# A change to a kernel

A Trainium2 kernel in Tile. Each change is traced through the code before it is run; then its result is given, and at the end why.

## The inputs

From the reference program:

~~~python
D_MODEL = 2048
BATCH = 1
SEQ = 512
DEPTH = 1
DEC_BATCH = 8
DEC_SEQ = 1
PAST_LEN = 2048
PAGE_SIZE = 128
N_META = 16
HG_WIDTH = D_MODEL // 2
AT_WIDTH = D_MODEL - HG_WIDTH
HG_DK = 128
HG_DV = 128
HG_HEADS = HG_WIDTH // HG_DV
HG_KW = HG_HEADS * HG_DK
AT_DQK = 64
AT_DV = 2 * AT_DQK
AT_HEADS = AT_WIDTH // AT_DV
AT_QKW = AT_HEADS * 2 * AT_DQK
N_BUCKETS = 32
MAX_DISTANCE = 128
MAX_EXACT = N_BUCKETS // 2
CHUNK = 64
Q_BLOCK = 128
RMS_EPS = 1e-6
NEG_INF = -1e30
PROJ_WIDTHS = [HG_KW, HG_KW, HG_WIDTH, HG_WIDTH, AT_QKW, AT_QKW, AT_WIDTH, AT_WIDTH]
D_IN = sum(PROJ_WIDTHS)
SPLIT_OFFSETS = [int(v) for v in np.cumsum(PROJ_WIDTHS)[:-1]]
kernel_name = "hymba_hgrn2_diffattn_decode_step"
_drawn_inputs = setup_inputs
def setup_inputs(seed: int = 0) -> dict:
    key = jax.random.key(seed)
    ks = jax.random.split(key, 16)
    n_pages = PAST_LEN // PAGE_SIZE
    n_phys = (5 * DEC_BATCH * n_pages + 3) // 4
    perm = jax.random.permutation(ks[5], n_phys)[:DEC_BATCH * n_pages]
    page_table = perm.reshape(DEC_BATCH, n_pages).astype(jnp.int32)
    f32 = jnp.float32
    return {
        "x_prompt": jax.random.normal(ks[0], (BATCH, SEQ, D_MODEL), f32),
        "x_sample": jax.random.normal(ks[1], (DEC_BATCH, DEC_SEQ, D_MODEL), f32),
        "cache_k": jax.random.normal(ks[2], (DEPTH, n_phys, PAGE_SIZE, AT_HEADS, 2 * AT_DQK), f32),
        "cache_v": jax.random.normal(ks[3], (DEPTH, n_phys, PAGE_SIZE, AT_HEADS, AT_DV), f32),
        "state_hgrn": 0.3 * jax.random.normal(ks[4], (DEPTH, DEC_BATCH, HG_HEADS, HG_DK, HG_DV), f32),
        "page_table": page_table,
        "meta_tokens": jax.random.normal(ks[6], (N_META, D_MODEL), f32),
        "rel_bias": 0.1 * jax.random.normal(ks[7], (N_BUCKETS, AT_HEADS), f32),
        "hgrn_lb": 0.1 * jax.random.normal(ks[8], (DEPTH + 1, HG_KW), f32),
        "norm_g": 1.0 + 0.02 * jax.random.normal(ks[9], (DEPTH, D_MODEL), f32),
        "w_in": jax.random.normal(ks[10], (DEPTH, D_MODEL, D_IN), f32) * D_MODEL ** -0.5,
        "hgrn_norm_g": 1.0 + 0.02 * jax.random.normal(ks[11], (DEPTH, HG_DV), f32),
        "diff_norm_g": 1.0 + 0.02 * jax.random.normal(ks[12], (DEPTH, AT_DV), f32),
        "diff_lambda": 0.1 * jax.random.normal(ks[13], (DEPTH, 4, AT_DQK), f32),
        "w_out": jax.random.normal(ks[14], (DEPTH, D_MODEL, D_MODEL), f32) * D_MODEL ** -0.5,
        "final_norm_g": 1.0 + 0.02 * jax.random.normal(ks[15], (D_MODEL,), f32),
    }
def setup_inputs(seed=0):
    import zlib
    import numpy as np
    out = dict(_drawn_inputs(seed))
    spreads = {}
    factors = {'rel_bias': 2.863,
     'hgrn_norm_g': 6.319,
     'diff_norm_g': 8.0,
     'diff_lambda': 8.0,
     'final_norm_g': 2.722}
    for name, (base, spread) in spreads.items():
        noise = np.random.default_rng([zlib.crc32(name.encode()), seed]).standard_normal(out[name].shape)
        drawn = base * np.exp(spread * noise) if base else spread * noise
        out[name] = __import__('jax').numpy.asarray(drawn.astype(out[name].dtype))
    for name, factor in factors.items():
        out[name] = (out[name] * factor).astype(out[name].dtype)
    return out
~~~

## The kernel

This version passes the check below. Parts that the changes do not touch are left out, as marked.

~~~python
import math
from contextlib import ExitStack
import numpy as np
import concourse.bass as bass
import concourse.tile as tile
from concourse import mybir
from concourse._compat import with_exitstack
F32 = mybir.dt.float32
F32R = mybir.dt.float32r
U32 = mybir.dt.uint32
I32 = mybir.dt.int32
AF = mybir.ActivationFunctionType
ALU = mybir.AluOpType
AX = mybir.AxisListType
P = 128
D = 2048
KC = D // P
SEQ = 512
NS = 8
NM = 16
CK = NM + SEQ + NS
CQ = SEQ + NS
S0 = SEQ
K0 = NM + SEQ
NKEY = NM + SEQ
H = 8
NPG = 16
NPHYS = 160
CHUNK = 64
EPS = 1e-6
NEG = -1e30
LAM_INIT = 0.8 - 0.6 * math.exp(-0.3 * 0)
W = 656
def rel_bucket(n):
    n = np.maximum(n, 0)
    nl = np.maximum(n, 16).astype(np.float32)
    large = 16 + (np.log(nl / np.float32(16)) / np.float32(math.log(128 / 16)) * np.float32(16)).astype(np.int32)
    return np.where(n < 16, n, np.minimum(large, 31))
def shape_constants():
    ident = np.eye(P, dtype=np.float32)
# ... lines 41 to 56 left out
OF = W
NOH = W + 3 * P
class Clock:
    LATENCY = 0.15
    def __init__(self):
        self.now = dict.fromkeys(("pe", "dve", "act", "pool", "dma"), 0.0)
        self.written, self.read = {}, {}
        self.rings = {}
    def __getitem__(self, e):
        return self.now[e]
    def tile(self, t, tag, bufs):
        ring = self.rings.setdefault(tag, [])
        name = t.tensor.name
        if len(ring) == bufs:
            old = ring.pop(0)
            self.read[name] = max(self.read.get(old, (0.0, ""))[0], self.written.get(old, (0.0, ""))[0]), ""
        ring.append(name)
        return t
    def issue(self, e, cost, outs, ins):
        start = self.now[e]
        for table, aps in ((self.written, ins + outs), (self.read, outs)):
            for ap in aps:
                t, by = table.get(ap.tensor.name, (0.0, e))
                if by != e:
                    start = max(start, t + self.LATENCY)
        self.now[e] = end = start + cost
        for ap in ins:
            n = ap.tensor.name
            self.read[n] = max(self.read.get(n, (0.0, "")), (end, e))
        for ap in outs:
            self.written[ap.tensor.name] = end, e
    def arrive(self, ap, mb):
        start = max(self.now["dma"], self.now["pe"], self.now["dve"])
        self.now["dma"] = start + mb * 3.0
        self.written[ap.tensor.name] = self.now["dma"] + 2.0, "dma"
class Counted:
    def __init__(self, eng, clock, name):
        self.eng, self.clock, self.name = eng, clock, name
    def __getattr__(self, op):
        f = getattr(self.eng, op)
        def call(*a, **k):
            r = f(*a, **k)
            aps = [x for x in a if hasattr(x, "free_size")]
            outs = [x for x in (k.get("out"), k.get("accum_out")) if x is not None]
            if "out" not in k:
                outs.append(aps.pop(0))
            ins = aps + [x for n, x in k.items() if hasattr(x, "free_size") and n not in ("out", "accum_out")]
            n = (ins[0] if op == "tensor_reduce" else outs[-1] if "out" not in k else outs[0]).free_size()
            if self.name == "pe":
                t = 0.11 if op == "transpose" else n / 2400 + 0.004 if ap_dtype(ins[0]) == F32R else 0.2 if n == 1 else max(0.11, n / 600)
            elif self.name == "dve":
                t = 0.065 + n / 960 + (0.06 if op in ("scalar_tensor_tensor", "tensor_tensor_reduce") else 0)
            elif self.name == "act":
                t = 0.07 + n / 1200
            else:
                t = n / 410
            self.clock.issue(self.name, t, outs, ins)
            return r
        return call
def ap_dtype(ap):
    return ap.dtype
@with_exitstack
def layer_kernel(ctx: ExitStack, tc: tile.TileContext, A):
    nc = tc.nc
    PSUM = bass.MemoryType.PSUM
    cp = ctx.enter_context(tc.tile_pool(name="const", bufs=1))
    big = ctx.enter_context(tc.tile_pool(name="big", bufs=1))
    wp = ctx.enter_context(tc.tile_pool(name="wp", bufs=2))
    mp = ctx.enter_context(tc.tile_pool(name="mp", bufs=1))
    sm = ctx.enter_context(tc.tile_pool(name="sm", bufs=2))
    psd = ctx.enter_context(tc.tile_pool(name="psd", bufs=3, space=PSUM))
    pst = ctx.enter_context(tc.tile_pool(name="pst", bufs=2, space=PSUM))
    pss = ctx.enter_context(tc.tile_pool(name="pss", bufs=2, space=PSUM))
    psv = ctx.enter_context(tc.tile_pool(name="psv", bufs=1, space=PSUM))
    dr = ctx.enter_context(tc.tile_pool(name="dr", bufs=1, space=bass.MemoryType.DRAM))
    clock = Clock()
    V, G, T = Counted(nc.vector, clock, "dve"), Counted(nc.gpsimd, clock, "pool"), Counted(nc.tensor, clock, "pe")
    load, store = nc.sync.dma_start, nc.scalar.dma_start
    EXPLN = "natural_log_exp_and_others"
    table = [None]
    def expln():
        if table[0] != EXPLN:
            nc.scalar.preload_act_table_set(EXPLN)
            table[0] = EXPLN
            clock.now["act"] += 1.3
    class Act(Counted):
        def activation(self, out, in_, func, **k):
            if func in (AF.Exp, AF.Ln):
                expln()
            elif func in (AF.Silu, AF.Sigmoid):
                if table[0] != func:
                    clock.now["act"] += 1.3
                table[0] = func
            return Counted.__getattr__(self, "activation")(out, in_, func, **k)
    S = Act(nc.scalar, clock, "act")
    expln()
    def tp(name):
        return clock.tile(pst.tile([P, 512], F32, name=name, tag="tp"), "tp", 2)
    def sc(name):
        return clock.tile(pss.tile([P, 512], F32, name=name, tag="sc"), "sc", 2)
    pre = ctx.enter_context(ExitStack())
    hw = pre.enter_context(tc.tile_pool(name="pre", bufs=1))
    ident = cp.tile([P, P], F32, name="ident")
    load(out=ident, in_=A["cst"][:, 0:P])
    xn = [P, P, P, P, NM + NS]
    xs = [None] * 5
    def load_x(j):
        xs[j] = hw.tile([P, D], F32, name=f"x{j}", tag=f"L{j % 4}")
        load(out=xs[j], in_=A["x_prompt"][0, j * P:(j + 1) * P, :])
    grow = hw.tile([1, D], F32, name="grow", tag="grow")
    store(out=grow, in_=A["norm_g"])
    rowg = hw.tile([KC, P], F32, name="rowg", tag="rowg")
    store(out=rowg, in_=A["norm_g"][0].rearrange("(k p) -> k p", p=P))
    xs4 = hw.tile([NM + NS, D], F32, name="x4", tag="L3")
    xs[4] = xs4
    load(out=xs4[0:NM, :], in_=A["meta_tokens"])
    load(out=xs4[NM:NM + NS, :], in_=A["x_sample"][:, 0, :])
    load_x(0)
    load_x(1)
    ones = cp.tile([P, P], F32, name="ones")
    G.memset(ones, 1.0)
    eps = cp.tile([P, 1], F32, name="eps")
    G.memset(eps, EPS)
    gB = hw.tile([P, D], F32, name="gB", tag="gB")
    warm = psv.tile([P, 512], F32, name="warm", tag="pv")
    def keep_warm(n):
        for _ in range(n):
            T.matmul(warm[:, :P], ones, ones, start=True, stop=True)
    GK = 4
    NPB = 6
    NG = KC // GK
    LEAD = 3
    def win(o):
        return A["w_in"][0, :, o * P:(o + 1) * P]
    HQ, HF, HI, HG, AQ, AK, AV, AG = (8 * i for i in range(8))
    blocks = []
    MID = NM + SEQ // 2
# ... lines 194 to 208 left out
    NIN = len(blocks)
    LASTP = ((0, 256), (256, CQ))
    for n in range(KC):
        blocks.append((f"o{n}", A["w_out"][0, :, n * P:(n + 1) * P], ((0, 256), (256, CQ)) if n < KC - 1 else LASTP))
    NB = len(blocks)
    raws, parts, psums = {}, {}, {}
    def load_raw(i):
        b, z = divmod(i, 2)
        if b < NB:
            raws[i] = wp.tile([P, KC // 2, P], F32, name="raw", tag="raw", bufs=3)
            clock.arrive(raws[i], 0.5)
            (store if i > 2 else load)(out=raws[i], in_=blocks[b][1][z * D // 2:(z + 1) * D // 2, :].rearrange("(k p) n -> p k n", p=P))
    def split(u):
        if u >= NB * NG:
            return
        b, g = divmod(u, NG)
        i, z = divmod(u, NG // 2)
        raw = raws[i][:, z * GK:(z + 1) * GK, :]
        hi = clock.tile(wp.tile([P, GK, P], F32R, name="hi", tag="hi", bufs=4), "hi", 4)
        lo = clock.tile(wp.tile([P, GK, P], F32R, name="lo", tag="lo", bufs=4), "lo", 4)
        S.copy(hi, raw)
        (V if lo_on_dve(b, g) else G).tensor_tensor(lo, raw, hi.bitcast(F32), op=ALU.subtract)
        parts[u] = (hi, lo)
        if z == 0 and i:
            load_raw(i + 2)
    def lo_on_dve(b, g):
        return True
    def group(u, mh, ml, only=None):
        b, g = divmod(u, NG)
        halves = blocks[b][2]
        keep = only is not None and only < len(halves) - 1
        if b not in psums:
            psums[b] = [clock.tile(psd.tile([P, c1 - c0], F32, name="ps", tag="ps"), "ps", 3) for c0, c1 in halves]
        hi, lo = parts[u] if keep else parts.pop(u)
        for z, ((c0, c1), ps) in enumerate(zip(halves, psums[b])):
            if only not in (None, z):
                continue
            for kk in range(GK):
                k = g * GK + kk
                T.matmul(ps, hi[:, kk, :], mh[g][:, kk, c0:c1], start=k == 0, stop=False)
                T.matmul(ps, hi[:, kk, :], ml[g][:, kk, c0:c1], start=False, stop=False)
            for kk in range(GK):
                k = g * GK + kk
                T.matmul(ps, lo[:, kk, :], mh[g][:, kk, c0:c1], start=False, stop=k == KC - 1)
    load_raw(0)
    xh = [big.tile([P, GK, CK], F32R, name=f"xh{g}", tag=f"xh{g}") for g in range(NG)]
    xl = [big.tile([P, GK, CK], F32R, name=f"xl{g}", tag=f"xl{g}") for g in range(NG)]
    junk = mp.tile([P, D], mybir.dt.bfloat16, name="junk", tag="aq")
    turn = [0]
    stats = {}
    def norm_stat(j):
        n = xn[j]
        ss = stats[j] = sm.tile([P, 1], F32, name="ss", bufs=5)
        S.activation(junk[:n], xs[j][:n], AF.Square, accum_out=ss[:n])
        S.activation(ss[:n], ss[:n], AF.Ln, scale=1.0 / D, bias=eps[:n])
        S.activation(ss[:n], ss[:n], AF.Exp, scale=-0.5)
    def norm_scale(j, q):
        cs = slice(q * 512, (q + 1) * 512)
        V.scalar_tensor_tensor(xs[j][:, cs], xs[j][:, cs], stats[j], gB[:, cs], op0=ALU.mult, op1=ALU.mult)
    def to_columns(j, g):
        turn[0] += 1
        t = (tp if turn[0] % 2 else sc)("t_x")
        for kk in range(GK):
            T.transpose(t[:, kk * P:(kk + 1) * P], xs[j][:, (g * GK + kk) * P:(g * GK + kk + 1) * P], ident)
        t3 = t.rearrange("p (k c) -> p k c", c=P)
        cs = slice(NM + j * P, NM + (j + 1) * P)
        S.copy(xh[g][:, :, cs], t3)
        V.tensor_tensor(xl[g][:, :, cs], t3, xh[g][:, :, cs].bitcast(F32), op=ALU.subtract)
# ... lines 277 to 287 left out
    tg = psd.tile([P, 512], F32, name="t_gx", tag="ps")
    T.transpose(tg[:, 0:KC], rowg, ident[:KC, :KC])
    gx = hw.tile([P, KC], F32, name="gx", tag="gx")
# ... lines 291 to 293 left out
    t = psd.tile([P, 512], F32, name="t_xs", tag="ps")
# ... lines 295 to 306 left out
    x24 = hw.tile([P, KC, 24], F32, name="x24", tag="x24")
    V.tensor_tensor(x24, t[:, :KC * 24].rearrange("p (k c) -> p k c", c=24), gx.unsqueeze(2).to_broadcast([P, KC, 24]), op=ALU.mult)
    def small_columns(g):
        for c0, c1, s0, s1 in ((0, NM, 0, NM), (K0, CK, NM, NM + NS)):
            xv = x24[:, g * GK:(g + 1) * GK, s0:s1]
            G.tensor_copy(xh[g][:, :, c0:c1], xv)
            G.tensor_tensor(xl[g][:, :, c0:c1], xv, xh[g][:, :, c0:c1].bitcast(F32), op=ALU.subtract)
# ... lines 314 to 358 left out
    rows = hw.tile([18, P], F32, name="rows", tag="rows")
    load(out=rows[0:16, :], in_=A["hgrn_lb"].rearrange("r (h p) -> (r h) p", p=P))
    load(out=rows[16:17, :], in_=A["hgrn_norm_g"])
    load(out=rows[17:18, :], in_=A["diff_norm_g"])
    oh = hw.tile([33, NOH], F32, name="oh", tag="oh")
    load(out=oh, in_=A["oh"])
    relb = hw.tile([33, H], F32, name="relb", tag="relb")
    V.memset(relb[32:33, :], NEG)
    load(out=relb[0:32, :], in_=A["rel_bias"])
    dl = hw.tile([P, 256], F32, name="dl", tag="dl")
    load(out=dl, in_=A["diff_lambda"].rearrange("a b c -> a (b c)").to_broadcast([P, 256]))
    ptab = cp.tile([1, P], I32, name="ptab")
    load(out=ptab, in_=A["page_table"].rearrange("(o s) p -> o (s p)", o=1))
    cst = cp.tile([P, P + CK], F32, name="cst")
    load(out=cst, in_=A["cst"][:, P:])
    pairm = cst[:, 0:P].bitcast(U32)
    scanm = cst[:, P:P + CK]
    dp = hw.tile([P, 2, 64], F32, name="dp", tag="dp")
    dlv = dl.rearrange("p (a b c) -> p a b c", a=2, b=2)
    nlam = cp.tile([P, 1], F32, name="nlam")
    lb = cp.tile([P, H], F32, name="lb")
    lb1 = cp.tile([P, H], F32, name="lb1")
    bm = cp.tile([P, 3, H], F32, name="bm")
    bdec = cp.tile([P, NPG, 2 * H], F32, name="bdec")
    b_far, b_near, b_new = bm[:, 0, :], bm[:, 1, :], bm[:, 2, :]
    rowd = dr.tile([H, W], F32, name="rowd")
    skew = dr.tile([H, P * W], F32, name="skew")
    gat = cp.tile([P, 1], F32, name="gat")
    cols = cp.tile([P, 18], F32, name="cols")
    ghg = cols[:, 16:17]
    def small_constants():
# ... lines 390 to 394 left out
        dsum = sm.tile([P, 2], F32, name="dsum", bufs=1)
        V.tensor_reduce(dsum, dp, axis=AX.X, op=ALU.add)
        lbm = sm.tile([P, H], F32, name="lbm", bufs=1)
        lbe = sm.tile([P, 2, H], F32, name="lbe", bufs=1)
        lbr = cols[:, 0:16].rearrange("p (r h) -> p r h", r=2)
        V.tensor_tensor(lbm, lbr[:, 0, :], lbr[:, 1, :], op=ALU.max)
        V.tensor_tensor(lbe, lbr, lbm.unsqueeze(1).to_broadcast([P, 2, H]), op=ALU.subtract)
# ... lines 402 to 404 left out
        brow = hw.tile([H, W], F32, name="brow", tag="brow")
# ... lines 406 to 432 left out
    aq = mp.tile([P, H, CQ], F32, name="aq")
    ak = [None] * H
    hgm = [None] * H
    akS = cp.tile([P, NS, H], F32, name="akS")
    avS = cp.tile([P, NS, H], F32, name="avS")
    oSa = cp.tile([P, NS, H], F32, name="oSa")
    oSh = cp.tile([P, H, NS], F32, name="oSh")
    wnew = cp.tile([P, NS, H], F32, name="wnew")
    snew = cp.tile([P, NS, H, 2], F32, name="snew")
    gSh = cp.tile([P, H, NS], F32, name="gSh")
    gSa = cp.tile([P, H, NS], F32, name="gSa")
    amask = [cp.tile([P, P], F32, name=f"am{i}") for i in range(2)]
    ktail = [cp.tile([P, 2 * NM], F32, name=f"kt{i}") for i in range(2)]
    for a in amask + ktail:
        G.memset(a, 0.0)
    slot = [0]
    flags = {}
    threads = []
    pages = []
    def flag(name):
        flags[name] = slot[0]
    def spawn(gen, *after, first=False):
        threads.insert(0 if first else len(threads), [gen, list(after), 0])
    def step_threads():
        ran = False
        for th in list(threads):
            if th[2] > slot[0] or any(flags.get(f, slot[0]) >= slot[0] for f in th[1]):
                continue
            ran = True
            try:
                w = next(th[0])
                th[2] = slot[0] + (w if isinstance(w, int) else 1)
                th[1] = [] if w is None or isinstance(w, int) else [w] if isinstance(w, str) else list(w)
            except StopIteration:
                threads.remove(th)
        return ran
    LATE, SOON = (3.0, 1.5, 4.0, 4.0), 0.0
    def fill():
        ph = 0 if "av0" not in flags else 1 if "attn7" not in flags else 2 if "hgrn7" not in flags else 3
        while clock["dve"] < clock["pe"] + LATE[ph]:
            i = done[0]
            if i < len(loaded) and clock.written[loaded[i].tensor.name][0] > clock["pe"] + SOON:
                break
            if not page_step():
                break
    def later(slots, **k):
        def gen():
            yield slots
            store(**k)
        spawn(gen())
    qd = dr.tile([NS, H * P], F32, name="qd")
    hvd = [dr.tile([NS, P], F32, name=f"hvd{h}") for h in range(H)]
    ck = A["cache_k"][0].rearrange("g t h d -> g t (h d)")
    cv = A["cache_v"][0].rearrange("g t h d -> g t (h d)")
    scs, qbs, ws, accs = {}, {}, {}, {}
    AHEAD = NPB - 1
    KA = 3
    steps = [("k", s, g) for s in range(KA) for g in range(NPG)]
    for s in range(NS):
        ks = [("k", s + KA, g) for g in range(NPG)] if s + KA < NS else []
        vs = [("v", s, g) for g in range(NPG)]
        if s:
            steps += ks[:2] + [x for i in range(NPG) for x in vs[i:i + 1] + ks[i + 2:i + 3]]
        else:
            steps += vs[:2] + [x for i in range(NPG) for x in ks[i:i + 1] + vs[i + 2:i + 3]]
    loaded = []
    done = [0]
    def load_pages(upto):
        while len(loaded) < min(upto, len(steps)):
            kind, s, g = steps[len(loaded)]
            i = s * NPG + g
            t = pg.tile([P, H * P], F32, name="pgt", tag="pg", bufs=NPB)
            r = nc.sync.value_load(ptab[0:1, i:i + 1], min_val=0, max_val=NPHYS - 1)
            load(out=t, in_=(ck if kind == "k" else cv)[bass.ds(r, 1), :, :].rearrange("o t c -> (o t) c"))
            loaded.append(t)
            clock.arrive(t, 0.5)
    half = [0]
    def load_q(s):
        if s < NS:
            qbs[s] = pg.tile([P, H * P], F32, name="qb", tag="acc" if s == 1 else "qb")
            clock.arrive(qbs[s], 0.5)
            load(out=qbs[s], in_=qd[s:s + 1, :].to_broadcast([P, H * P]))
    def page_step():
        i = done[0]
        if i >= len(steps):
            return False
        kind, s, g = steps[i]
        z = half[0]
        if z == 0:
            if kind == "k" and (flags.get("q", slot[0]) >= slot[0] or g == 0 and s >= KA and f"w{s - KA}" not in flags):
                return False
            if kind == "v" and (f"w{s}" not in flags or g == 0 and s and flags.get(f"pv{s - 1}", slot[0]) >= slot[0]):
                return False
            load_pages(i + 1)
            if g == 0 and kind == "k":
                scs[s] = sm.tile([P, NPG + 1, 2 * H], F32, name="scd", bufs=KA)
            elif g == 0:
                accs[s] = pg.tile([P, H, P], F32, name="acc", tag="acc")
        pt = loaded[i]
        if kind == "k":
            if z == 0:
                V.tensor_tensor(pt, pt, qbs[s], op=ALU.mult)
            else:
                V.tensor_reduce(scs[s][:, g, :], pt.rearrange("p (a d) -> p a d", d=64), axis=AX.X, op=ALU.add)
        else:
            acc, w = accs[s], ws[s]
            vt = pt.rearrange("p (h d) -> p h d", d=P)
            for h in range(z * H // 2, (z + 1) * H // 2):
                if g == 0:
                    V.tensor_scalar(acc[:, h, :], vt[:, h, :], w[:, g, h:h + 1], None, op0=ALU.mult)
                else:
                    V.scalar_tensor_tensor(acc[:, h, :], vt[:, h, :], w[:, g, h:h + 1], acc[:, h, :], op0=ALU.mult, op1=ALU.add)
        half[0] = 1 - z
        if z:
            if g == NPG - 1:
                if kind == "k":
                    if s != 1:
                        load_q(s + 1 if s else 2)
                    spawn(softmax_dec(s), "snew", *([f"w{s - 1}"] if s else []))
                else:
                    spawn(pv_end(s))
            done[0] += 1
            load_pages(i + 1 + AHEAD)
        return True
    def softmax_dec(s):
        sco = scs[s]
        scp = sco[:, 0:NPG, :]
        V.tensor_tensor(scp, scp, bdec, op=ALU.add)
        V.tensor_copy(sco[:, NPG, :], snew[:, s].rearrange("p h c -> p (h c)"))
        mx = sm.tile([P, 2 * H], F32, name="mx", bufs=1)
        V.tensor_reduce(mx, sco.rearrange("p g a -> p a g"), axis=AX.X, op=ALU.max)
        yield 2
        t = tp("t_mx")
        T.transpose(t[:2 * H, :P], mx, ident)
        m16 = sm.tile([2 * H, 1], F32, name="m16", bufs=1)
        V.tensor_reduce(m16, t[:2 * H, :P], axis=AX.X, op=ALU.max)
        yield 2
        t2 = tp("t_mb")
        T.matmul(t2[:, :2 * H], m16.to_broadcast([2 * H, P]), ident[:2 * H, :2 * H], start=True, stop=True)
        V.tensor_tensor(sco, sco, t2[:, :2 * H].unsqueeze(1).to_broadcast([P, NPG + 1, 2 * H]), op=ALU.subtract)
        yield
        S.activation(sco, sco, AF.Exp)
        yield
        rs = sm.tile([P, 2 * H], F32, name="rs", bufs=1)
        V.tensor_reduce(rs, scp.rearrange("p g a -> p a g"), axis=AX.X, op=ALU.add)
        yield 2
        t3 = tp("t_sum")
        T.matmul(t3[:, :2 * H], ones, rs, start=True, stop=True)
        cf = sm.tile([P, 2 * H], F32, name="cf", bufs=1)
        V.tensor_tensor(cf, t3[:, :2 * H], sco[:, NPG, :], op=ALU.add)
        V.reciprocal(cf, cf)
        c1 = cf.rearrange("p (h c) -> p h c", c=2)[:, :, 1]
        V.tensor_scalar(c1, c1, nlam, None, op0=ALU.mult)
        V.tensor_tensor(sco, sco, cf.unsqueeze(1).to_broadcast([P, NPG + 1, 2 * H]), op=ALU.mult)
        w = sm.tile([P, NPG, H], F32, name="wd", bufs=KA)
        scv = sco.rearrange("p g (h c) -> p g h c", c=2)
        V.tensor_tensor(w, scv[:, 0:NPG, :, 0], scv[:, 0:NPG, :, 1], op=ALU.add)
        V.tensor_tensor(wnew[:, s, :], scv[:, NPG, :, 0], scv[:, NPG, :, 1], op=ALU.add)
        ws[s] = w
        flag(f"w{s}")
    def pv_end(s):
        yield
        t = tp("t_o")
        for h in range(H):
            T.matmul(t[:, h:h + 1], accs[s][:, h, :], ones[:, 0:1], start=True, stop=True)
        S.copy(oSa[:, s, :], t[:, 0:H])
        flag(f"pv{s}")
    def decode_q():
        for b in range(2):
            qs = hw.tile([NS, 512], F32, name="qs", tag="t3", bufs=2)
            t = tp("t_q")
            for h in range(4):
                T.transpose(t[:NS, h * P:(h + 1) * P], aq[:, b * 4 + h, S0:S0 + NS], ident)
            S.activation(qs, t[:NS, :], AF.Copy, scale=-1.0)
            store(out=qd[:, b * 512:(b + 1) * 512], in_=qs)
        load_q(0)
        load_q(1)
        load_pages(AHEAD)
        flag("q")
        yield
    def decode_snew():
        pr = sm.tile([P, NS, H], F32, name="pr", bufs=1)
        G.tensor_tensor(pr, aq[:, :, S0:S0 + NS].rearrange("p h s -> p s h"), akS, op=ALU.mult)
        yield
        for c in range(2):
            cs = slice(c * 64, (c + 1) * 64)
            t = tp("t_sn")
            T.matmul(t[:, :NS * H], ones[cs, :], pr[cs].rearrange("p s h -> p (s h)"), start=True, stop=True)
            V.tensor_tensor(snew[:, :, :, c], b_new.unsqueeze(1).to_broadcast([P, NS, H]),
                            t[:, :NS * H].rearrange("p (s h) -> p s h", h=H), op=ALU.subtract)
        flag("snew")
        yield
    def to_tok(src, h, name, tag, dst, dst_s):
# ... lines 626 to 630 left out
        tok = hw.tile([P, 5, P], F32, name=name, tag=tag, bufs=2)
# ... lines 632 to 637 left out
    def k_out(h):
        to_tok(ak[h], h, "ktok", "t5", A["k_prompt"], A["k_sample"])
        yield
    def norm_chain(o, n, g, name, sq=None):
        if sq is None:
            sq = hw.tile([P, 512], F32, name="sq", tag="t6")[:, :n]
        S.activation(sq, o, AF.Square)
        yield
        t = tp("t_" + name)
        T.matmul(t[:, :n], ones, sq, start=True, stop=True)
        S.activation(sq, t[:, :n], AF.Ln, scale=1.0 / P, bias=eps)
        S.activation(sq, sq, AF.Exp, scale=-0.5)
        yield
        fill()
        V.scalar_tensor_tensor(o, o, g, sq, op0=ALU.mult, op1=ALU.mult)
    avs = {}
    def attn_head(h):
        av = avs[h]
        strip = hw.tile([P, 528], F32, name="strip", tag="t1", bufs=2)
        flat = skew[h]
        clock.arrive(strip, 0.25)
        load(out=strip, in_=bass.AP(tensor=flat.tensor, offset=flat.offset, ap=[[W - 1, P], [1, 528]]))
# ... lines 660 to 664 left out
        heads[h] = dict(h=h, strip=strip, vtok=vtok, nm=sm.tile([P, 3, 4], F32, name="nm"),
                        s1=sm.tile([P, 4, 2], F32, name="s1"))
# ... lines 667 to 669 left out
    def attn():
        live = {}
        for n in range(4 * H + 4):
# ... lines 673 to 678 left out
            if i4:
                a, jj = i4["head"], i4["j"]
                o = psv.tile([P, 512], F32, name="o", tag="pv")
# ... lines 682 to 689 left out
            if i3:
# ... lines 691 to 697 left out
                i3["wT"] = hw.tile([P, 512], F32, name="wT", tag="t4", bufs=2)
                S.copy(i3["wT"][:, :L2], t[:, :L2])
                i3["wmT"] = sm.tile([NM, P], F32, name="wmT")
# ... lines 701 to 706 left out
            if n < 4 * H:
                L = (j + 1) * P + NM
# ... lines 709 to 719 left out
            if i2:
# ... lines 721 to 723 left out
                r = sm.tile([P, 2], F32, name="r")
# ... lines 725 to 730 left out
            if n < 4 * H:
                a = head
                x0 = 384 - j * P
                for c in range(2):
                    p = hw.tile([P, NKEY], F32, name=f"p{c}", tag=f"t{2 + c}", bufs=3 - c)
# ... lines 736 to 745 left out
    def tl(n, tag, bufs):
        return hw.tile([P, CK], F32, name=n, tag=tag, bufs=bufs)
    def hgrn(h):
        f = fts[h]
        kx, b = tl("hk", "t1", 2), tl("hb", "t1", 2)
        S.activation(f, f, AF.Identity, scale=lb1[:, h:h + 1], bias=lb[:, h:h + 1])
        S.activation(kx, f, AF.Identity, scale=-1.0, bias=1.0)
        S.activation(f, f, AF.Ln)
        yield
        V.tensor_tensor_scan(b, scanm, f, 0.0, op0=ALU.mult, op1=ALU.add)
# ... lines 756 to 771 left out
        vt = tp("t_hvt")
        for j in range(4):
            T.transpose(vt[:, j * P:(j + 1) * P], v[:, NM + j * P:NM + (j + 1) * P], ident)
        hv8 = sm.tile([NS, P], F32, name="hv8", bufs=1)
        S.copy(hv8, t[:NS, 0:P])
        store(out=hvd[h], in_=hv8)
        vkm = sm.tile([NM, 2, P], F32, name="vkm", bufs=1)
        S.copy(vkm[:, 0, :], t[:NM, P:2 * P])
        vtok = hw.tile([P, 4, P], F32, name="hvtok", tag="t5", bufs=2)
        S.copy(vtok.rearrange("p j d -> p (j d)"), vt)
        yield
        sd = pg.tile([P, NS, P], F32, name="sd", tag="pg", bufs=NPB)
        clock.arrive(sd, 0.5)
        load(out=sd, in_=A["state_hgrn"][0, :, h].rearrange("s k v -> k s v"))
        vb = pg.tile([P, NS, P], F32, name="vb", tag="pg", bufs=NPB)
        clock.arrive(vb, 0.5)
        load(out=vb, in_=hvd[h].rearrange("(o s) d -> o s d", o=1).to_broadcast([P, NS, P]))
        kt = tp("t_hkt")
        for j in range(4):
# ... lines 791 to 794 left out
        ktok = hw.tile([P, 4, P], F32, name="hktok", tag="t4", bufs=2)
# ... lines 796 to 799 left out
        st = sm.tile([P, P], F32, name="st", tag="st", bufs=5)
# ... lines 801 to 803 left out
        o = mp.tile([P, CQ], F32, name="hgm", tag=f"ak{h}")
# ... lines 805 to 807 left out
        for j in range(5):
            if prev:
                am, s0, s1, jj = prev
                op = psv.tile([P, 512], F32, name="ho", tag="pv")
# ... lines 812 to 824 left out
            if j < 4:
# ... lines 826 to 829 left out
                s1 = sm.tile([P, P], F32, name="st", tag="st", bufs=5)
                V.scalar_tensor_tensor(s1, s0, eb[:, q0 + CHUNK - 1:q0 + CHUNK], u0[:, :P], op0=ALU.mult, op1=ALU.add)
                st = sm.tile([P, P], F32, name="st", tag="st", bufs=5)
# ... lines 833 to 849 left out
    def evac(ps, dst, name):
        for (c0, c1), p in zip(blocks[bidx[name]][2], ps):
            o_ = 0 if dst.free_size() == CK else NM
            S.activation(dst[:, c0 - o_:c1 - o_], p, AF.Copy, scale=-0.125 if name[:2] == "aq" else 1.0)
    bidx = {b[0]: i for i, b in enumerate(blocks)}
    def block_done(name, ps):
        kind, h = name[:2], int(name[2:]) if name[0] != "o" else 0
# ... lines 857 to 861 left out
        elif kind == "ak":
            ak[h] = mp.tile([P, CK], F32, name=f"ak{h}", tag=f"ak{h}")
# ... lines 864 to 868 left out
        elif kind == "av":
            avs[h] = hw.tile([P, CK], F32, name="av", tag="t0", bufs=1)
# ... lines 871 to 883 left out
        elif kind == "hq":
            qe = qes[h] = hw.tile([P, CQ], F32, name="qe", tag="t3", bufs=2)
# ... lines 886 to 890 left out
        elif kind in ("hg", "ag"):
            g = hw.tile([P, CQ], F32, name="gate", tag="t3", bufs=2)
# ... lines 893 to 901 left out
        else:
            out_block(int(name[1:]), ps)
    def gate(g, mix, gs, last=False):
        e = V if last else G
        e.tensor_tensor(mix[:, 0:SEQ], mix[:, 0:SEQ], g[:, 0:SEQ], op=ALU.mult)
        e.tensor_copy(gs, g[:, S0:CQ])
        yield
    mh, ml = [None] * NG, [None] * NG
    def mixed(k):
        return hgm[k] if k < H else aq[:, k - H, :]
    def mix_split(k, c0, c1):
        g, kk = divmod(k, GK)
        if mh[g] is None:
            mh[g] = big.tile([P, GK, CQ], F32R, name=f"mh{g}", tag=f"xh{g}")
            ml[g] = big.tile([P, GK, CQ], F32R, name=f"ml{g}", tag=f"xl{g}")
        hi, lo = mh[g][:, kk, c0:c1], ml[g][:, kk, c0:c1]
        S.copy(hi, mixed(k)[:, c0:c1])
        V.tensor_tensor(lo, mixed(k)[:, c0:c1], hi.bitcast(F32), op=ALU.subtract)
    def decode_norm(k0):
        o, g, gs = (oSh.rearrange("p h s -> p (h s)"), ghg, gSh) if k0 == 0 else (oSa.rearrange("p s h -> p (s h)"), gat, gSa)
        if k0:
            V.tensor_tensor(wnew, wnew, avS, op=ALU.mult)
            V.tensor_tensor(oSa, oSa, wnew, op=ALU.add)
        sq = sm.tile([P, NS * H], F32, name="sqs", bufs=1)
        yield from norm_chain(o, NS * H, g, "rs", sq)
        flag(f"dnorm{k0}")
    def decode_mix(gg):
        k0 = gg * GK % H
        gs, ov = (gSh, oSh) if gg < 2 else (gSa, oSa.rearrange("p s h -> p h s"))
        gv = gs[:, k0:k0 + GK, :]
        V.tensor_tensor(gv, gv, ov[:, k0:k0 + GK, :], op=ALU.mult)
        V.tensor_copy(mh[gg][:, :, S0:CQ], gv)
        V.tensor_tensor(ml[gg][:, :, S0:CQ], gv, mh[gg][:, :, S0:CQ].bitcast(F32), op=ALU.subtract)
    NQ = 4
    QW = D // NQ
    xr, xsm, stat = {}, {}, {}
    def out_load(q):
        xr[q] = hw.tile([P, 4, QW], F32, name=f"xr{q}", tag=f"xr{q}")
        load(out=xr[q], in_=A["x_prompt"][0, :, q * QW:(q + 1) * QW].rearrange("(j p) d -> p j d", p=P))
        xsm[q] = hw.tile([NS, QW], F32, name=f"xsm{q}", tag=f"xsm{q}")
        load(out=xsm[q], in_=A["x_sample"][:, 0, q * QW:(q + 1) * QW])
    def out_block(n, ps):
        y = hw.tile([P, CQ], F32, name="y", tag="y", bufs=2)
        S.copy(y[:, 0:256], ps[0])
        S.copy(y[:, 256:CQ], ps[1])
        spawn(out_tok(n, y), f"o{n}")
    def squares(q, j0, j1, s):
        for j in range(j0, j1):
            square(xr[q][:, j, :], P, stat[0][:, j, q:q + 1], j % 2)
        if s:
            square(xsm[q], NS, stat[0][:NS, 4, q:q + 1], True)
    def square(x, n, out, on_act):
        if on_act:
            junk = sc("junk")
            S.activation(junk[:n, :QW], x, AF.Square, accum_out=out)
        else:
            V.tensor_tensor_reduce(vjunk[:n], x, x, 1.0, 0.0, op0=ALU.mult, op1=ALU.add, accum_out=out)
    def add_res(n, y, j0, j1, s):
        q, c = divmod(n, KC // NQ)
        cs = slice(c * P, (c + 1) * P)
        t = tp("t_y")
        for j in range(j0, j1):
            T.transpose(t[:, j * P:(j + 1) * P], y[:, j * P:(j + 1) * P], ident)
        xc = xr[q][:, j0:j1, cs]
        V.tensor_tensor(xc, xc, t[:, j0 * P:j1 * P].rearrange("p (j d) -> p j d", d=P), op=ALU.add)
        if s:
            t = tp("t_ys")
            T.transpose(t[:NS, :P], y[:, S0:CQ], ident)
            V.tensor_tensor(xsm[q][:, cs], xsm[q][:, cs], t[:NS, :P], op=ALU.add)
    def out_tok(n, y):
        q, c = divmod(n, KC // NQ)
        add_res(n, y, 0, 4, True)
        if c == KC // NQ - 1:
            yield
            squares(q, 0, 4, True)
            yield
            gq = gfin[:, q * QW:(q + 1) * QW]
            G.tensor_tensor(xr[q], xr[q], gq.unsqueeze(1).to_broadcast([P, 4, QW]), op=ALU.mult)
            G.tensor_tensor(xsm[q], xsm[q], gq[:NS], op=ALU.mult)
        yield
    def out_last(z, ps):
# ... lines 983 to 986 left out
        if z == 0:
            stat["y"] = hw.tile([P, CQ], F32, name="y", tag="y", bufs=2)
            stat["r"] = sm.tile([P, 5], F32, name="rfin", bufs=1)
# ... lines 990 to 998 left out
        S.activation(rs, rs, AF.Ln, scale=1.0 / D, bias=eps)
        S.activation(rs, rs, AF.Exp, scale=-0.5)
# ... lines 1001 to 1024 left out
    for u in range(NG, (NB - 1) * NG):
        slot[0] += 1
        b, g = divmod(u, NG)
        if b == 5 and g == 0:
# ... lines 1029 to 1031 left out
            pg = mid.enter_context(tc.tile_pool(name="pg", bufs=1))
            hw = mid.enter_context(tc.tile_pool(name="hw", bufs=1))
        if b == NIN - 1 and g == 1:
            while any(f"hnorm{h}" not in flags for h in range(H)) or any(f"dnorm{k0}" not in flags for k0 in (0, H)):
                step_threads()
                page_step()
                slot[0] += 1
        if b == NIN and g == 0:
            mid.close()
            hw = ctx.enter_context(tc.tile_pool(name="epi", bufs=1))
            gfin = hw.tile([P, D], F32, name="gfin")
            store(out=gfin, in_=A["final_norm_g"].rearrange("(o d) -> o d", o=1).to_broadcast([P, D]))
            stat[0] = sm.tile([P, 5, NQ], F32, name="stat", bufs=1)
            out_load(0)
            vjunk = hw.tile([P, QW], F32, name="vjunk")
# ... lines 1047 to 1063 left out
        fill()
    while threads:
        slot[0] += 1
        step_threads()
    b = NB - 1
# ... lines 1069 to 1075 left out
    for ins in list(nc.cur_bb.bb.instructions):
        e = ins.engine
        if e in last:
            tc.add_manual_dep(ins, last[e].name, mybir.DependencyInfo(mybir.DependencyClass.NoSync, mybir.DependencyReason.DATA),
                              reason="order of issue")
        last[e] = ins
_INS = ["x_prompt", "x_sample", "cache_k", "cache_v", "state_hgrn", "page_table", "meta_tokens", "rel_bias",
        "hgrn_lb", "norm_g", "w_in", "hgrn_norm_g", "diff_norm_g", "diff_lambda", "w_out", "final_norm_g"]
_OUTS = [("y_prompt", (1, SEQ, D)), ("y_sample", (NS, 1, D)), ("k_prompt", (1, 1, NM + SEQ, H, P)),
         ("v_prompt", (1, 1, NM + SEQ, H, P)), ("s_prompt", (1, 1, H, P, P)), ("k_sample", (1, NS, 1, H, P)),
         ("v_sample", (1, NS, 1, H, P)), ("s_sample", (1, NS, H, P, P))]
def kernel(**inputs):
# ... lines 1088 to 1093 left out
    for n, a in given.items():
        arrays[f"in_{n}"] = a
        aps[n] = nc.dram_tensor(f"in_{n}", a.shape, mybir.dt.from_np(a.dtype), kind="ExternalInput").ap()
    for n, shape in _OUTS:
        aps[n] = nc.dram_tensor(f"out_{n}", shape, F32, kind="ExternalOutput").ap()
# ... lines 1099 to 1103 left out
~~~

## The check

Each version is built for the chip and then run in the instruction-level simulator with its race detector on. The run must end, and the outputs must be finite and agree with the reference within bounds. A version can fail by a data race, a semaphore race, a deadlock, NaN or inf, wrong values, a read of memory that it has not written, or a refusal by the build. The simulator fills memory that was never written with NaN and refuses most reads of bytes that still belong to an earlier tile. Tile gives a tile its slot at its first write; tiles of one tag take their slots in the order in which the code first writes them, while other ready work may be reordered; a deadlock over slots is found when the kernel is built.

## Change 1, to the kernel above

~~~diff
--- before.py
+++ after.py
@@ -57,11 +57,13 @@
 OF = W
 NOH = W + 3 * P
 class Clock:
-    LATENCY = 0.15
+    LATENCY = 0.07
     def __init__(self):
         self.now = dict.fromkeys(("pe", "dve", "act", "pool", "dma"), 0.0)
         self.written, self.read = {}, {}
         self.rings = {}
+        self.held = [(0.0, 0.0)]
+        self.pool_held = 0.0
     def __getitem__(self, e):
         return self.now[e]
     def tile(self, t, tag, bufs):
@@ -72,14 +74,31 @@
             self.read[name] = max(self.read.get(old, (0.0, ""))[0], self.written.get(old, (0.0, ""))[0]), ""
         ring.append(name)
         return t
-    def issue(self, e, cost, outs, ins):
+    def port(self, t):
+        for a, b in self.held:
+            if a <= t < b:
+                t = b
+        return t
+    def issue(self, e, cost, outs, ins, latency=0.08, shared=False):
         start = self.now[e]
         for table, aps in ((self.written, ins + outs), (self.read, outs)):
             for ap in aps:
                 t, by = table.get(ap.tensor.name, (0.0, e))
                 if by != e:
                     start = max(start, t + self.LATENCY)
+        if e == "pool":
+            start = self.port(start)
+            self.pool_held = start + cost
+        elif shared:
+            start = max(start, self.pool_held)
+            a, b = self.held[-1]
+            self.held = self.held[-40:]
+            if start - b < 0.03:
+                self.held[-1] = (a, start + cost)
+            else:
+                self.held.append((start, start + cost))
         self.now[e] = end = start + cost
+        end += latency
         for ap in ins:
             n = ap.tensor.name
             self.read[n] = max(self.read.get(n, (0.0, "")), (end, e))
@@ -101,18 +120,36 @@
             if "out" not in k:
                 outs.append(aps.pop(0))
             ins = aps + [x for n, x in k.items() if hasattr(x, "free_size") and n not in ("out", "accum_out")]
-            n = (ins[0] if op == "tensor_reduce" else outs[-1] if "out" not in k else outs[0]).free_size()
+            n = max(ins[0].free_size(), 1) if op == "tensor_reduce" else (outs[-1] if "out" not in k else outs[0]).free_size()
+            late, shared = 0.08, False
+            from_psum = any(in_psum(x) for x in ins + outs)
+            wide = [x for x in ins if x.free_size() > 1 and not in_psum(x)]
             if self.name == "pe":
-                t = 0.11 if op == "transpose" else n / 2400 + 0.004 if ap_dtype(ins[0]) == F32R else 0.2 if n == 1 else max(0.11, n / 600)
+                late = 0.165
+                if op == "transpose":
+                    t = 0.11
+                elif ap_dtype(ins[0]) == F32R:
+                    t = max(0.11, n / 2400 + 0.0115)
+                else:
+                    t = 2 * max(0.118, n / 1200 + min(ins[0].free_size(), P) / 1200)
+                    if ins[0].partition_size() <= 64:
+                        t /= 2
             elif self.name == "dve":
-                t = 0.065 + n / 960 + (0.06 if op in ("scalar_tensor_tensor", "tensor_tensor_reduce") else 0)
+                two = op in ("scalar_tensor_tensor", "tensor_tensor_reduce")
+                one = op in ("tensor_scalar", "tensor_copy") and not from_psum
+                t = (0.13 if two or op == "tensor_scalar" else 0.075) + n / (1920 if one else 960) * (2 if op == "tensor_tensor_scan" else 1)
+                if op == "tensor_tensor_reduce":
+                    t += 0.13
+                shared = len(wide) >= 2 or one and n > 64
             elif self.name == "act":
-                t = 0.07 + n / 1200
+                t = n / 1200 + (0.055 if from_psum else 0.095) + (0.09 if hasattr(k.get("scale"), "free_size") or k.get("accum_out") is not None else 0)
             else:
-                t = n / 410
-            self.clock.issue(self.name, t, outs, ins)
+                t = 0.07 + n / 430
+            self.clock.issue(self.name, t, outs, ins, late, shared)
             return r
         return call
+def in_psum(ap):
+    return ap.space == bass.MemoryType.PSUM
 def ap_dtype(ap):
     return ap.dtype
 @with_exitstack
@@ -183,7 +220,7 @@
         for _ in range(n):
             T.matmul(warm[:, :P], ones, ones, start=True, stop=True)
     GK = 4
-    NPB = 6
+    NKB, NPB = 2, 2
     NG = KC // GK
     LEAD = 3
     def win(o):
@@ -227,12 +264,10 @@
         hi = clock.tile(wp.tile([P, GK, P], F32R, name="hi", tag="hi", bufs=4), "hi", 4)
         lo = clock.tile(wp.tile([P, GK, P], F32R, name="lo", tag="lo", bufs=4), "lo", 4)
         S.copy(hi, raw)
-        (V if lo_on_dve(b, g) else G).tensor_tensor(lo, raw, hi.bitcast(F32), op=ALU.subtract)
+        V.tensor_tensor(lo, raw, hi.bitcast(F32), op=ALU.subtract)
         parts[u] = (hi, lo)
         if z == 0 and i:
             load_raw(i + 2)
-    def lo_on_dve(b, g):
-        return True
     def group(u, mh, ml, only=None):
         b, g = divmod(u, NG)
         halves = blocks[b][2]
@@ -430,6 +465,7 @@
         flag("const")
     for g in range(NG):
         split(NG + g)
+    KA = 3
     aq = mp.tile([P, H, CQ], F32, name="aq")
     ak = [None] * H
     hgm = [None] * H
@@ -471,7 +507,7 @@
         ph = 0 if "av0" not in flags else 1 if "attn7" not in flags else 2 if "hgrn7" not in flags else 3
         while clock["dve"] < clock["pe"] + LATE[ph]:
             i = done[0]
-            if i < len(loaded) and clock.written[loaded[i].tensor.name][0] > clock["pe"] + SOON:
+            if i < len(kloaded) and any(clock.written[t.tensor.name][0] > clock["pe"] + SOON for t in (kloaded[i], qbs[ksteps[i][0]])):
                 break
             if not page_step():
                 break
@@ -485,75 +521,85 @@
     ck = A["cache_k"][0].rearrange("g t h d -> g t (h d)")
     cv = A["cache_v"][0].rearrange("g t h d -> g t (h d)")
     scs, qbs, ws, accs = {}, {}, {}, {}
-    AHEAD = NPB - 1
-    KA = 3
-    steps = [("k", s, g) for s in range(KA) for g in range(NPG)]
-    for s in range(NS):
-        ks = [("k", s + KA, g) for g in range(NPG)] if s + KA < NS else []
-        vs = [("v", s, g) for g in range(NPG)]
-        if s:
-            steps += ks[:2] + [x for i in range(NPG) for x in vs[i:i + 1] + ks[i + 2:i + 3]]
-        else:
-            steps += vs[:2] + [x for i in range(NPG) for x in ks[i:i + 1] + vs[i + 2:i + 3]]
-    loaded = []
-    done = [0]
-    def load_pages(upto):
-        while len(loaded) < min(upto, len(steps)):
-            kind, s, g = steps[len(loaded)]
-            i = s * NPG + g
-            t = pg.tile([P, H * P], F32, name="pgt", tag="pg", bufs=NPB)
-            r = nc.sync.value_load(ptab[0:1, i:i + 1], min_val=0, max_val=NPHYS - 1)
-            load(out=t, in_=(ck if kind == "k" else cv)[bass.ds(r, 1), :, :].rearrange("o t c -> (o t) c"))
-            loaded.append(t)
-            clock.arrive(t, 0.5)
+    VB = 2
+    NVB = NPG // VB
+    ksteps = [(s, g) for s in range(NS) for g in range(NPG)]
+    vsteps = [(s, n) for s in range(NS) for n in range(NVB)]
+    kloaded, vloaded = [], []
+    done, vdone = [0], [0]
+    def load_page(src, i, tag, bufs):
+        t = pg.tile([P, H * P], F32, name="pgt", tag=tag, bufs=bufs)
+        r = nc.sync.value_load(ptab[0:1, i:i + 1], min_val=0, max_val=NPHYS - 1)
+        load(out=t, in_=src[bass.ds(r, 1), :, :].rearrange("o t c -> (o t) c"))
+        clock.arrive(t, 0.5)
+        return t
+    def load_keys(upto):
+        while len(kloaded) < min(upto, len(ksteps)):
+            kloaded.append(load_page(ck, len(kloaded), "kp", NKB))
+    def load_values():
+        n = len(vloaded)
+        if n < len(vsteps):
+            s, m = vsteps[n]
+            vloaded.append([load_page(cv, s * NPG + m * VB + i, "pg", NPB) for i in range(VB)])
     half = [0]
     def load_q(s):
         if s < NS:
-            qbs[s] = pg.tile([P, H * P], F32, name="qb", tag="acc" if s == 1 else "qb")
+            qbs[s] = pg.tile([P, H * P], F32, name="qb", tag="qb")
             clock.arrive(qbs[s], 0.5)
             load(out=qbs[s], in_=qd[s:s + 1, :].to_broadcast([P, H * P]))
     def page_step():
         i = done[0]
-        if i >= len(steps):
+        if i >= len(ksteps):
             return False
-        kind, s, g = steps[i]
+        s, g = ksteps[i]
         z = half[0]
         if z == 0:
-            if kind == "k" and (flags.get("q", slot[0]) >= slot[0] or g == 0 and s >= KA and f"w{s - KA}" not in flags):
+            if flags.get("q", slot[0]) >= slot[0] or g == 0 and s >= KA and f"pv{s - KA}" not in flags:
                 return False
-            if kind == "v" and (f"w{s}" not in flags or g == 0 and s and flags.get(f"pv{s - 1}", slot[0]) >= slot[0]):
-                return False
-            load_pages(i + 1)
-            if g == 0 and kind == "k":
+            load_keys(i + 1)
+            if g == 0:
                 scs[s] = sm.tile([P, NPG + 1, 2 * H], F32, name="scd", bufs=KA)
-            elif g == 0:
-                accs[s] = pg.tile([P, H, P], F32, name="acc", tag="acc")
-        pt = loaded[i]
-        if kind == "k":
-            if z == 0:
-                V.tensor_tensor(pt, pt, qbs[s], op=ALU.mult)
-            else:
-                V.tensor_reduce(scs[s][:, g, :], pt.rearrange("p (a d) -> p a d", d=64), axis=AX.X, op=ALU.add)
+        pt = kloaded[i]
+        if z == 0:
+            V.tensor_tensor(pt, pt, qbs[s], op=ALU.mult)
         else:
-            acc, w = accs[s], ws[s]
-            vt = pt.rearrange("p (h d) -> p h d", d=P)
-            for h in range(z * H // 2, (z + 1) * H // 2):
-                if g == 0:
-                    V.tensor_scalar(acc[:, h, :], vt[:, h, :], w[:, g, h:h + 1], None, op0=ALU.mult)
-                else:
-                    V.scalar_tensor_tensor(acc[:, h, :], vt[:, h, :], w[:, g, h:h + 1], acc[:, h, :], op0=ALU.mult, op1=ALU.add)
+            V.tensor_reduce(scs[s][:, g, :], pt.rearrange("p (a d) -> p a d", d=64), axis=AX.X, op=ALU.add)
         half[0] = 1 - z
         if z:
             if g == NPG - 1:
-                if kind == "k":
-                    if s != 1:
-                        load_q(s + 1 if s else 2)
-                    spawn(softmax_dec(s), "snew", *([f"w{s - 1}"] if s else []))
-                else:
-                    spawn(pv_end(s))
+                load_q(s + 1)
+                spawn(softmax_dec(s), "snew", *([f"w{s - 1}"] if s else []))
             done[0] += 1
-            load_pages(i + 1 + AHEAD)
+            load_keys(i + 1 + NKB)
         return True
+    def value_step(landed=True):
+        n = vdone[0]
+        if n >= len(vsteps) or n >= len(vloaded):
+            return
+        s, m = vsteps[n]
+        if flags.get(f"w{s}", slot[0]) >= slot[0] or m == 0 and s and flags.get(f"pv{s - 1}", slot[0]) >= slot[0]:
+            return
+        if landed and any(clock.written[t.tensor.name][0] > clock["pe"] for t in vloaded[n]):
+            return
+        po = tp("t_pv")
+        wb = [ws[s][:, m * VB + i:m * VB + i + 32 // H, :].rearrange("p g h -> p (g h)") for i in range(VB)]
+        for r in range(VB // 2):
+            for j in range(4):
+                i = 2 * r + j // 2
+                T.matmul(po[32 * j:32 * j + 32, :], wb[i], vloaded[n][i][:, j % 2 * 512:(j % 2 + 1) * 512],
+                         start=r == 0, stop=r == VB // 2 - 1)
+        if m == 0:
+            accs[s] = pg.tile([P, 512], F32, name="acc", tag="acc")
+            V.tensor_copy(accs[s], po)
+        else:
+            V.tensor_tensor(accs[s], accs[s], po, op=ALU.add)
+        vdone[0] += 1
+        def more():
+            yield 2
+            load_values()
+        spawn(more())
+        if m == NVB - 1:
+            spawn(pv_end(s))
     def softmax_dec(s):
         sco = scs[s]
         scp = sco[:, 0:NPG, :]
@@ -584,18 +630,21 @@
         c1 = cf.rearrange("p (h c) -> p h c", c=2)[:, :, 1]
         V.tensor_scalar(c1, c1, nlam, None, op0=ALU.mult)
         V.tensor_tensor(sco, sco, cf.unsqueeze(1).to_broadcast([P, NPG + 1, 2 * H]), op=ALU.mult)
-        w = sm.tile([P, NPG, H], F32, name="wd", bufs=KA)
+        w = sm.tile([P, NPG + 32 // H - 1, H], F32, name="wd", bufs=KA)
+        G.memset(w[:, NPG:, :], 0.0)
         scv = sco.rearrange("p g (h c) -> p g h c", c=2)
-        V.tensor_tensor(w, scv[:, 0:NPG, :, 0], scv[:, 0:NPG, :, 1], op=ALU.add)
+        V.tensor_tensor(w[:, 0:NPG, :], scv[:, 0:NPG, :, 0], scv[:, 0:NPG, :, 1], op=ALU.add)
         V.tensor_tensor(wnew[:, s, :], scv[:, NPG, :, 0], scv[:, NPG, :, 1], op=ALU.add)
         ws[s] = w
         flag(f"w{s}")
     def pv_end(s):
         yield
         t = tp("t_o")
-        for h in range(H):
-            T.matmul(t[:, h:h + 1], accs[s][:, h, :], ones[:, 0:1], start=True, stop=True)
-        S.copy(oSa[:, s, :], t[:, 0:H])
+        for c in range(4):
+            T.transpose(t[:, c * P:(c + 1) * P], accs[s][:, c * P:(c + 1) * P], ident)
+        parts_ = [bass.AP(tensor=t.tensor, offset=t.offset + o, ap=[list(t.ap[0]), [36, 2], [P + 1, 4]]) for o in (0, 64)]
+        V.tensor_copy(oSa[:, s, :].rearrange("p (a c) -> p a c", c=4), parts_[0])
+        V.tensor_tensor(oSa[:, s, :].rearrange("p (a c) -> p a c", c=4), oSa[:, s, :].rearrange("p (a c) -> p a c", c=4), parts_[1], op=ALU.add)
         flag(f"pv{s}")
     def decode_q():
         for b in range(2):
@@ -606,8 +655,8 @@
             S.activation(qs, t[:NS, :], AF.Copy, scale=-1.0)
             store(out=qd[:, b * 512:(b + 1) * 512], in_=qs)
         load_q(0)
-        load_q(1)
-        load_pages(AHEAD)
+        load_keys(NKB)
+        load_values()
         flag("q")
         yield
     def decode_snew():
@@ -780,10 +829,10 @@
         vtok = hw.tile([P, 4, P], F32, name="hvtok", tag="t5", bufs=2)
         S.copy(vtok.rearrange("p j d -> p (j d)"), vt)
         yield
-        sd = pg.tile([P, NS, P], F32, name="sd", tag="pg", bufs=NPB)
+        sd = pg.tile([P, NS, P], F32, name="sd", tag="sd")
         clock.arrive(sd, 0.5)
         load(out=sd, in_=A["state_hgrn"][0, :, h].rearrange("s k v -> k s v"))
-        vb = pg.tile([P, NS, P], F32, name="vb", tag="pg", bufs=NPB)
+        vb = pg.tile([P, NS, P], F32, name="vb", tag="vb")
         clock.arrive(vb, 0.5)
         load(out=vb, in_=hvd[h].rearrange("(o s) d -> o s d", o=1).to_broadcast([P, NS, P]))
         kt = tp("t_hkt")
@@ -1035,6 +1084,7 @@
             while any(f"hnorm{h}" not in flags for h in range(H)) or any(f"dnorm{k0}" not in flags for k0 in (0, H)):
                 step_threads()
                 page_step()
+                value_step(False)
                 slot[0] += 1
         if b == NIN and g == 0:
             mid.close()
@@ -1061,6 +1111,7 @@
                     mix_split(k, 0, SEQ)
                 decode_mix(g)
         step_threads()
+        value_step()
         fill()
     while threads:
         slot[0] += 1
~~~

### Trace

**Step 1. The hunks, in order.**
- `Clock`: `LATENCY` 0.07, new `held`, `pool_held` and `port`; `issue` gains two arguments. Host numbers only.
- `Counted`: new cost formulas, `in_psum`, `partition_size`.
- `NPB` goes from 6 to 2, and `NKB = 2` is new.
- `split`: `lo` is always on V.
- `KA = 3` moves up.
- `fill`: tests the key page and `qbs`.
- Page code: `ksteps`/`vsteps`; tags "kp" (2), "pg" (2), "qb" (1) and "acc" (1, now [P,512]).
- New `value_step`: PE matmuls into a "tp" bank, then a DVE accumulate.
- `softmax_dec`: `w` has 19 page rows, and the last 3 are memset by Pool.
- `pv_end`: four transposes and two hand-built PSUM views.
- `decode_q`: loads `qb` 0, two key pages and two value pages.
- `hgrn`: `sd` and `vb` get tags of their own, one slot each.
- Main loop: `value_step` is called in two places.

**Step 2. Clock.** Do the new formulas index something absent? For `memset`, `ins` is empty; `ins[0]` is read only for `tensor_reduce` and PE operations, which have inputs. `self.held[-1]` exists from `[(0.0, 0.0)]`. With `accum_out` given, `outs[-1]` is still the main output. The clock only steers how early fills and value steps are emitted. It closes at `t = n / 1200 + ...` and its siblings, which emit nothing.

**Step 3. `split`.** `lo_on_dve` returned True always, so `V.tensor_tensor(lo, ...)` is the same instruction.

**Step 4. Key ring.** `decode_q` calls `load_keys(2)`: pages 0 and 1 take both slots. `page_step` i=0, z=0 calls `load_keys(1)`, a no-op. At z=1, `load_keys(0 + 1 + 2)` loads page 2, after the multiply and reduce of page 0 are emitted. Middle, i=63: pages up to 65 are loaded, and pages 64 and 65 are live. Last, i=127: `min(130, 128)` loads nothing. The count i+1+NKB looks one larger than the old AHEAD=5 of 6, but page i has been read in full by then, so 2 live pages fit 2 slots. For its slot, every load from page 2 on waits only on DVE work earlier in the code.

**Step 5. `qb`.** One slot. `load_q(s + 1)` comes at g=15, z=1, after the last multiply with `qbs[s]`. For s=0 it loads 1, for s=7 nothing. `fill` reads `qbs[ksteps[i][0]]`: at i=16, s=1, it was loaded at i=15. Before `decode_q`, `kloaded` is empty and the test is skipped. At i=128, `i < len(kloaded)` is false.

**Step 6. Value ring.** `load_values()` appends pages 0 and 1 as `vloaded[0]`. Step 0 reads both, then `more` loads pages 2 and 3 at least two slots later. At n=1 before that, `n >= len(vloaded)` returns. Last, n=63: s=7, m=7, pages 126 and 127; the following `more` finds n=64 and stops. For their slots, the loads from page 2 on wait only on matmuls already emitted. Once `w{s}` is flagged, `vloaded` advances through the pages of s without `page_step`, so the keys of s+3, which wait for `pv{s}`, and the values of s do not block each other.

**Step 7. Matmul shapes.** `wb[i]` is `w[:, m*2+i : m*2+i+4, :]`, flattened to [128, 32]. First trip, m=0: pages 0-3 and 1-4. Middle, m=4: 8-11 and 9-12. Last, m=7, i=1: 15-18, inside 19. Rows 16-18 come from `G.memset(w[:, NPG:, :], 0.0)`, rows 0-15 from the DVE add. All are written before `flag(f"w{s}")`, and Tile orders Pool and DVE against PE.
Moving operand: 512 fp32 columns, output one 2 KiB bank.

**Step 8. Flags in the bank.** r is only 0, so all four matmuls have `start` and `stop` true. Does a later `start` clear an earlier result? Outputs sit at partitions 0, 32, 64 and 96, one quadrant each. The Trainium skill, "PSUM — Partial Sum Buffer", says `first_mm` clears bits, not data, over the bank in the written quadrants only. Nothing accumulates across matmuls either. K is 128 for all, so no two row tiles meet in the bank. "TensorE: Matmul & The Clock Gate" allows output starts at 0/32/64/96 as the column tile. Whether this builder infers a tile at 96 without an explicit position is not printed; that stays a residual risk.

**Step 9. Values.** j=0: page i=0, columns 0-511, heads 0-3. j=1: page 0, heads 4-7. j=2,3: the same for page 1. Useful cells: head h<4 at row h, columns 128h up; head 4+c at row 36+c, columns 128c up; page 1 is 64 rows lower. Rows 8-31 of each quadrant hold finite products of other pages' weights, which are never picked.
All 128 rows of `accs[s]` are written by `V.tensor_copy(accs[s], po)` at m=0 and added to for m=1..7. The DVE add has one PSUM input, which is legal.

**Step 10. `pv_end`.** After transposing, column c*128+r holds row r of block c. Head c needs 129c; head 4+c needs 128c+36+c = 36+129c. The AP `[[..],[36,2],[129,4]]` gives exactly these; offset 64 gives 64+129c and 100+129c, rows 64+c and 100+c. The largest is 100+387 = 487, inside 512. The output order a*4+c is h. Later dims step within the partition and dim 0 is the tile's own. Each output lands on all 128 d values, as the old ones-matmul gave.
The second operation reads `oSa` and one PSUM view. Closed.

**Step 11. Lifetimes of `w`, `scd` and `acc`.** Three `w` slots: `softmax_dec(3)` follows keys of s=3, which need `pv0` in flags, so every reader of `w` 0 has been emitted. `scd` 0 is finished by then too. `acc` has one slot: m=0 of s=1 needs `pv0` flagged in an earlier slot, so its transposes are out. `tp` tiles: `po` is read in the same call, before any other thread runs.

**Step 12. Can the drain loop stall?** Each trip runs `step_threads`, `page_step`, `value_step(False)` and raises `slot`. Say keys of s=3 wait for `pv0`: values of s=0 wait only for `w0` and their loads, and `more` wakes after two slots. So `pv0` comes, and on to `pv7`. The spawn of `decode_norm` is left out; its read of `oSa` needs `pv7`. After `mid.close()`, `value_step()` returns at n=64. Before `pg` exists, `vloaded` is empty.

**Step 13. `sd` and `vb` with one slot.** Could `hgrn(h+1)` load `sd` before `hgrn(h)` emits its last read, blocking the sync queue? The readers and the spawning in `block_done` are left out. Printed neighbours `hv8` and `vkm` already use `bufs=1`, but they may be read earlier, so this stays open and unproven.

**Step 14. Space.** Mid phase: "pg" pool before 24+4+4 = 32 KiB; now 8+8+4+2+4+4 = 30 KiB. `wd` grows 96 bytes × 3 = 288 in `sm`, so mid phase shrinks by 1760 bytes. The pre phase gains the 288. Printed tiles: big 68608, wp 28672, mp 33792, const about 9152, sm about 11328 before growth, pre about 60128: 211680 bytes, now 211968, against about 212,800 (about 208 KiB). It fits on printed lines by about 800 bytes; tiles in omitted lines prevent an exact total. PSUM pools are unchanged: 3+2+2+1 banks.

**Step 15. Weighing.** No fault is shown. The residual risks are the start at partition 96, the single `sd` slot and the pre-phase margin. The riskiest new access is the pair of diagonal PSUM views, closed by `[[36, 2], [P + 1, 4]]` at offsets 0 and 64 matching `po[32 * j:32 * j + 32, :]`. The forecast is that it passes.

Verdict before the run: it passes the check (chance of passing: 76 in 100).

### Result

The version passed the check.

## Why change 1 passed

A near version deadlocked:

~~~text
DeadlockException: Deadlock detected!
Tile wd_10715 (needed by I-10716, InstMemset from kernel.py::117) is waiting for a slot of tag 'wd' (without tag= or offset=, a tile's tag is its name) of pool 'sm' (bufs=3); all of that tag's slots are held by wd_6387, wd_7627, wd_9203.
Tile pgt_10731 (needed by I-10741, InstDMACopy from kernel.py::533) is waiting for a slot of tag 'kp' of pool 'pg' (bufs=2); all of that tag's slots are held by pgt_10515, pgt_10579.
If the tiles on a line above must be live at the same time, raise bufs= for their tag or give some of them another tag.
  line 1150, in kernel: with tile.TileContext(nc) as tc:
~~~

From that version to this one:

~~~diff
--- before.py
+++ after.py
@@ -555,5 +555,5 @@
         z = half[0]
         if z == 0:
-            if flags.get("q", slot[0]) >= slot[0] or g == 0 and s >= KA and f"w{s - KA}" not in flags:
+            if flags.get("q", slot[0]) >= slot[0] or g == 0 and s >= KA and f"pv{s - KA}" not in flags:
                 return False
             load_keys(i + 1)
~~~

The place most likely to break is the ring of three `wd` tiles, because `softmax_dec(s)` takes a fourth at s=3. Each `value_step` reads `ws[s]` until m=7. Only after that is `pv_end(s)` spawned, and it sets `flag(f"pv{s}")` after its transposes. The key gate `f"pv{s - KA}" not in flags` therefore holds back the keys of s=3, and with them `softmax_dec(3)`, until every matmul that reads w0 stands earlier in the code.

The near version tested `w{s - KA}`, which is set as soon as w0 exists. The message shows I-10716, an `InstMemset`, needing a fourth `wd` while wd_6387, wd_7627 and wd_9203 hold all three slots. That fits `G.memset(w[:, NPG:, :], 0.0)` in `softmax_dec(3)`.

Likely some matmuls on w0 were emitted after it. The DVE add into the new `w` waits for the slot. Later DVE work, chained by "order of issue", waits behind it: the reads of `po` that free "tp" banks, and the reads of the two `kp` pages, which would explain the second line.

The rule comes from the message and the code: a slot is free only after its tile's last access, here its last reader, and where each engine's work is chained by "order of issue", that access must not stand behind the tile that wants the slot.

The trace in hindsight. The forecast was right. Step 11 decided it: keys of s=3 "need `pv0` in flags, so every reader of `w` 0 has been emitted", which is exactly the line the near version lacked. Step 12 rightly showed that the stricter gate cannot stall itself. 

Recounted: 19 rows of `w`, 64 value steps, a largest PSUM offset of 487, and 211968 bytes in the pre phase all agree.

Step 12's `decode_norm` spawn and step 13's readers of `sd` rested on left-out lines. Step 8's start at partition 96 rested on unprinted builder behaviour. The pass settles, for the build and simulator, the partition start, the single `sd` and `vb` slots and the pre-phase space. It does not settle the partition start for a chip.

To carry over. When a change moves a tile's readers into steps that are emitted separately from its producer, check that the gate before the tile allocated `bufs` rounds later tests that the last reader has been emitted, not merely that the tile has been produced.
